# Two-layer backbone with Fourier mixing, gated convolution, attention and output projection

A Trainium2 kernel in raw Bass, and a series of changes to it. Each change is traced through the code, then its result is given.

Each of the two layers runs in six stages. In every stage the sync, tensor, scalar, vector and GpSimd engines run their own programs and then raise `stage_left` through a drain, and `stage_begin` waits for five such increments per finished stage. Tokens pass through in nine groups of 256 or eighteen tiles of 128, with `groups` and `pairs` rolling the middle trips into `Fori` loops over two alternating buffers. The input and output projections split their operands into a high and a low part and accumulate three products per term in PSUM, which the scalar and vector engines evacuate. Most results that cross stages go through DRAM scratch tensors such as `fa_scr` and `sga_scr`, and explicit semaphore counts that grow over both layers order the loads, the stores and the reuse of PSUM banks and buffers.

## The inputs

The reference program's inputs, by name, type and shape:

~~~text
x_prompt: float32 [1, 256, 1024]
x_sample: float32 [1, 2048, 1024]
cache_k: float32 [1, 2, 512, 4, 128]
cache_v: float32 [1, 2, 512, 4, 128]
c: float32 [1, 1024]
c_ctx: float32 [1024]
norm_g: float32 [2, 1024]
w_mod: float32 [2, 1024, 3072]
b_mod: float32 [2, 3072]
w_in: float32 [2, 1024, 3584]
conv_w: float32 [2, 3, 256]
conv_b: float32 [2, 256]
lam_vec: float32 [2, 4, 64]
subln_g: float32 [2, 128]
w_out: float32 [2, 1024, 1024]
final_g: float32 [1024]
~~~

## The kernel

This version passes the check below. Parts that the changes do not touch are left out, as marked.

~~~python
from contextlib import ExitStack
import math
import numpy as np
import concourse.bass as bass
from concourse import mybir
F32 = mybir.dt.float32
F32R = mybir.dt.float32r
BF16 = mybir.dt.bfloat16
ACT = mybir.ActivationFunctionType
ALU = mybir.AluOpType
AX_X = mybir.AxisListType.X
P = 128
D = 1024
KT = D // P
DEPTH = 2
NS = 2048
NP = 256
NTOK = NS + NP
TILES = NTOK // P
PAST = 512
G = 256
NG = NTOK // G
HEADS = 4
HD = 64
QKW = 2 * HD
AW = HEADS * QKW
FW = 256
CW = 256
WT = 2 * FW + 4 * CW
WN = 4 * AW
MT = WT // P
KEYS = PAST + NS
HALF = KEYS // 2
KTILES = KEYS // P
EPS = 1e-6
NH = NS // 2
SCALE = HD ** -0.5
GRID_W = 64
T_ORDER = [("fa", 0), ("fa", 1), ("ga", 0), ("ga", 1), ("cg", 0), ("hc", 0), ("gb", 0), ("bg", 0),
           ("cg", 1), ("hc", 1), ("gb", 1), ("bg", 1)]
T_COLUMN = {"fa": 0, "ga": FW, "bg": 2 * FW, "cg": 2 * FW + CW, "hc": 2 * FW + 2 * CW, "gb": 2 * FW + 3 * CW}
T_ACT = [m for m, (w, _) in enumerate(T_ORDER) if w not in ("hc", "bg")]
T_DVE = [m for m, (w, _) in enumerate(T_ORDER) if w in ("hc", "bg")]
T_BANKS = 6
T_FILL_AFTER = {3: 0, 5: 1, 7: 2, 9: 3}
N_FILL_AFTER = {0: 0, 1: 1, 4: 2, 5: 3}
A_ORDER = [("q", 0), ("q", 1), ("t", 0), ("q", 2), ("t", 1), ("v", 0), ("q", 3), ("t", 2), ("v", 1), ("t", 3),
           ("v", 2), ("t", 4), ("v", 3), ("v", 4)]
def backbone(nc, ins, y_all, new_k, new_v):
    es = ExitStack()
    with es:
        def scratch(name, shape):
            return nc.dram_tensor(name, shape, F32, kind="Internal").ap()
        x_scr = scratch("x_scr", (NTOK, D))
        fa_scr = scratch("fa_scr", (NG, P, 2, G))
        sga_scr = scratch("sga_scr", (NG, P, 2, G))
        yt_scr = scratch("yt_scr", (P, 4, NTOK))
        q_scr = scratch("q_scr", (TILES, P, 8, 2, P))
        k_scr = scratch("k_scr", (P, 8, KEYS + NP))
        v_scr = scratch("v_scr", (NTOK, AW))
        sgc_scr = scratch("sgc_scr", (NTOK, AW))
        o_scr = scratch("o_scr", (NTOK, AW))
        def keep(name, shape, dt=F32):
            return es.enter_context(nc.sbuf_tensor(name, shape, dt))
        id_sb = keep("id_sb", [P, P])
# ... lines 66 to 83 left out
        def region(prefix, shapes):
            with ExitStack() as st:
                return {n: st.enter_context(nc.sbuf_tensor(prefix + n, s, d)) for n, s, d in shapes}
# ... lines 87 to 89 left out
        M = region("m_", [("w0", [P, 3 * D], F32), ("w1", [P, 3 * D], F32), ("dg", [P, 2 * KT, P], F32)])
        with ExitStack() as conv_stack:
            z = conv_stack.enter_context(nc.sbuf_tensor("conv_z", [P, 2, NTOK], F32))
            bgs = conv_stack.enter_context(nc.sbuf_tensor("conv_bgs", [P, 2, NTOK], F32))
            T = region("t_", norm_bufs + [
# ... lines 95 to 97 left out
            F = region("f_", [
# ... lines 99 to 105 left out
        N = region("n_", norm_bufs + [
# ... lines 107 to 110 left out
        A = region("a_", [
# ... lines 112 to 117 left out
        B = region("b_", [
# ... lines 119 to 122 left out
        O = region("o_", [
# ... lines 124 to 132 left out
        psum = es.enter_context(nc.psum_tensor("psum", [P, 8, 512], F32))
        sems = {}
        def S(name):
            if name not in sems:
                sems[name] = es.enter_context(nc.semaphore(name))
            return sems[name]
        def wait(eng, name, value):
            if isinstance(value, int) and value <= 0:
                return
            eng.wait_ge(S(name), value)
        STAGES = 6
        def stage_begin(eng, l, n):
            wait(eng, "stage_left", 5 * (STAGES * l + n))
        def stage_end(eng):
            eng.drain().then_inc(S("stage_left"), 1)
        def groups(eng, first, pair, last):
            first(0, 0)
            with eng.Fori(0, 3) as m:
                pair(2 * m + 1, 1)
                pair(2 * m + 2, 0)
            pair(7, 1)
            last(8, 0)
        def pairs(eng, body):
            body(0)
            with eng.Fori(1, TILES // 2 - 1) as m:
                body(m)
        def x_load(sp, p, R, l, i, cnt):
            for s in (0, 1):
                if not (isinstance(i, int) and i == 0):
                    wait(sp, p + "tr", l * 4 * NG + 4 * (i - 1) + 2 * s + 2)
                src = ins["x_all"] if l == 0 else x_scr
                r0 = i * G + s * P
                sp.dma_start(R[f"xt{s}"][:], src[bass.ds(r0, P), :]).then_inc(S(p + f"x{s}"), 16)
        def norm_act(act, p, R, l, i):
            for s in (0, 1):
                wait(act, p + f"x{s}", 16 * (l * NG + i + 1))
                if s == 0:
                    wait(act, p + "ms", l * NG + i)
                wait(act, p + "sq", 2 * (l * NG + i) + s)
                nc.scalar.activation(R["junk"][:], R[f"xt{s}"][:], ACT.Square, accum_out=sqsum[:, s:s + 1]).then_inc(S(p + "sq"), 1)
        def norm_pool(pool, p, l, i):
            wait(pool, p + "ms", l * NG + i + 1)
            nc.gpsimd.tensor_tensor(rstd[:, bass.ds(2 * i, 2)], meansq[:], neg_half[:, 0:2], ALU.pow).then_inc(S(p + "rs"), 1)
        def norm_dve(dve, p, R, l, i, stats):
            if stats:
                wait(dve, p + "sq", 2 * (l * NG + i + 1))
                wait(dve, p + "rs", l * NG + i)
                nc.vector.tensor_scalar(meansq[:], sqsum[:], 1.0 / D, EPS, ALU.mult, ALU.add).then_inc(S(p + "ms"), 1)
                wait(dve, p + "rs", l * NG + i + 1)
            for s in (0, 1):
                wait(dve, p + f"x{s}", 16 * (l * NG + i + 1))
                xt = R[f"xt{s}"]
                nc.vector.tensor_scalar(xt[:], xt[:], rstd[:, bass.ds(2 * i + s, 1)], None, ALU.mult).then_inc(S(p + "xn"), 1)
        def fill_pe(pe, p, R, l, i, q):
            s, kh = q // 2, q % 2
            n = l * 4 * NG + 4 * i + q
            wait(pe, p + "xn", l * 2 * NG + 2 * i + s + 1)
            if not (isinstance(i, int) and i == 0 and q < 2):
                wait(pe, p + "ev", n - 1)
            for kk in range(4):
                k = 4 * kh + kk
                last = nc.tensor.transpose(psum[:, 6 + q % 2, kk * P:(kk + 1) * P], R[f"xt{s}"][:, k * P:(k + 1) * P], id_sb[:])
            last.then_inc(S(p + "tr"), 1)
        def fill_act(act, p, R, l, i, q):
# ... lines 197 to 200 left out
            if not (isinstance(i, int) and i == 0 and q < 2):
                wait(act, p + "lo", n - 1)
            for kk in range(4):
                k = 4 * kh + kk
# ... lines 205 to 207 left out
        def fill_dve(dve, p, R, l, i, b, q, mm_per_group):
            s, kh = q // 2, q % 2
            n = l * 4 * NG + 4 * i + q
            wait(dve, p + "ev", n + 1)
            if not (isinstance(i, int) and i == 0):
                wait(dve, p + "mm", mm_per_group * (l * NG + i - 1))
            nc.vector.tensor_copy(R[f"hh{b}"][:, 4 * kh:4 * kh + 4, s * P:(s + 1) * P], R["hf"][:, q % 2]).then_inc(S(p + "hi"), 1)
        def fill_pool(pool, p, R, l, i, b, q, mm_per_group):
            s, kh = q // 2, q % 2
            wait(pool, p + "hi", l * 4 * NG + 4 * i + q + 1)
            hi = R[f"hh{b}"][:, 4 * kh:4 * kh + 4, s * P:(s + 1) * P]
            nc.gpsimd.tensor_tensor(R[f"hl{b}"][:, 4 * kh:4 * kh + 4, s * P:(s + 1) * P], R["hf"][:, q % 2], hi.bitcast(F32),
                                    ALU.subtract).then_inc(S(p + "lo"), 1)
        def weights_sp(sp, p, l, src, stage, chunks, width):
            for n in range(KT * chunks):
                k, c = n // chunks, n % chunks
                wait(sp, p + "wl", l * KT * chunks + n - 1 if n >= 2 else 0)
                sp.dma_start(stage[n % 2][:], src[l, k * P:(k + 1) * P, c * width:(c + 1) * width]).then_inc(S(p + f"w{n % 2}"), 16)
        def weights_act(act, p, l, stage, hi, chunks, width):
            for n in range(KT * chunks):
                k, c = n // chunks, n % chunks
                wait(act, p + f"w{n % 2}", 16 * (l * KT * chunks // 2 + n // 2 + 1))
                nc.scalar.activation(hi[:, k, c * width:(c + 1) * width], stage[n % 2][:], ACT.Copy).then_inc(S(p + "wh"), 1)
        def weights_dve(dve, p, l, stage, hi, lo, chunks, width):
            for n in range(KT * chunks):
                k, c = n // chunks, n % chunks
                wait(dve, p + "wh", l * KT * chunks + n + 1)
                nc.vector.tensor_tensor(lo[:, k, c * width:(c + 1) * width], stage[n % 2][:],
                                        hi[:, k, c * width:(c + 1) * width].bitcast(F32), ALU.subtract).then_inc(S(p + "wl"), 1)
        def split_products(out, terms, inc=None):
            n = len(terms)
            for j, ((wh, wl), (xh, xl)) in enumerate(terms):
                nc.tensor.matmul(out, wh, xh, start=(j == 0), stop=False)
                nc.tensor.matmul(out, wh, xl, start=False, stop=False)
                last = nc.tensor.matmul(out, wl, xh, start=False, stop=(j == n - 1))
            return last
        T_STAGE = [T["ws0"], T["ws1"]]
        N_STAGE = [N["m1"], N["m2"]]
        O_STAGE = [O["ws0"], O["ws1"]]
        block = es.enter_context(nc.Block())
        @block.sync
        def _(sp):
            for dst, name in ((id_sb[:], "ident"), (cond_in[:], "cond"), (bmod_sb[:], "b_mod"), (ng_sb[:], "norm_g"), (conv_sb[:], "conv_wb")):
                sp.dma_start(dst, ins[name]).then_inc(S("consts"), 16)
            for l in range(DEPTH):
                stage_begin(sp, l, 0)
                sp.dma_start(lam_in[:], ins["lam_vec"][l:l + 1].partition_broadcast(P)).then_inc(S("lam_in"), 16)
                for k in range(KT):
                    wait(sp, "mod_mm", l * KT + k - 1 if k >= 2 else 0)
                    sp.dma_start(M[f"w{k % 2}"][:], ins["w_mod"][l, k * P:(k + 1) * P, :]).then_inc(S(f"mod_w{k % 2}"), 16)
                wait(sp, f"mod_w{1}", 16 * (l + 1) * KT // 2)
                wait(sp, "lam_in", 16 * (l + 1))
                stage_end(sp)
                stage_begin(sp, l, 1)
                x_load(sp, "t_", T, l, 0, None)
                weights_sp(sp, "t_", l, ins["w_in_t"], T_STAGE, 2, WT // 2)
                def t_group(i, b, nxt=True):
                    if nxt:
                        x_load(sp, "t_", T, l, i + 1, None)
                    for j, (w, scr) in enumerate((("fa", fa_scr), ("ga", sga_scr))):
                        wait(sp, "t_act", len(T_ACT) * (l * NG + i) + 2 * j + 2)
                        sp.dma_start(scr[bass.ds(i, 1)].rearrange("g p j n -> (g p) j n"), T[w][:]).then_inc(S("t_st_" + w), 16)
                groups(sp, t_group, t_group, lambda i, b: t_group(i, b, False))
                wait(sp, "t_st_fa", 16 * (l + 1) * NG)
                wait(sp, "t_st_ga", 16 * (l + 1) * NG)
                stage_end(sp)
                stage_begin(sp, l, 2)
                def by_group(dst, scr):
                    return [(dst[:, j].rearrange("p (g n) -> p g n", g=NG), scr[:, :, j].rearrange("g p n -> p g n")) for j in (0, 1)]
                for dst, src in by_group(F["fa"], fa_scr) + [(F["cc"][:], ins["chan_cos"]), (F["cs"][:], ins["chan_sin"])]:
                    sp.dma_start(dst, src).then_inc(S("f_in"), 16)
                for dst, src in ((F["ct"], ins["seq_cos"][0]), (F["st"], ins["seq_sin"][0]), (F["sr"], ins["sign_row"]),
                                 (F["scol"], ins["sign_col"]), (F["pc"], ins["prompt_cos"]), (F["ps"], ins["prompt_sin"])):
                    sp.dma_start(dst[:], src).then_inc(S("f_tab"), 16)
                for dst, src in by_group(F["sga"], sga_scr):
                    sp.dma_start(dst, src).then_inc(S("f_sga"), 16)
                wait(sp, "f_sd", l * 4 + 2)
                for dst, src in ((F["ct"], ins["seq_cos"][1]), (F["st"], ins["seq_sin"][1])):
                    sp.dma_start(dst[:], src).then_inc(S("f_tab2"), 16)
                for j in (0, 1):
                    wait(sp, "cv_y", l * 2 + j + 1)
                    sp.dma_start(yt_scr[:, 2 + j, :], F["cy"][:]).then_inc(S("cv_st"), 16)
                wait(sp, "f_ya", l + 1)
                sp.dma_start(yt_scr[:, 0:2, :], F["ya"][:]).then_inc(S("f_st"), 16)
                wait(sp, "f_st", 16 * (l + 1))
                wait(sp, "cv_st", 32 * (l + 1))
                stage_end(sp)
                stage_begin(sp, l, 3)
                x_load(sp, "n_", N, l, 0, None)
                weights_sp(sp, "n_", l, ins["w_in_n"], N_STAGE, 4, WN // 4)
                def k_store(fill, col, f):
                    wait(sp, "n_flo", fill + 1)
                    sp.dma_start(k_scr[:, 4 * f:4 * f + 4, bass.ds(col, P)], N["kst"][:]).then_inc(S("n_kst"), 16)
                for t in range(PAST // P):
                    wait(sp, "n_wl", (l + 1) * KT * 4)
                    wait(sp, "n_dup", l * 40 + t)
                    sp.dma_start(N["m1"][:], ins["cache_k"][l, t * P:(t + 1) * P, :]).then_inc(S("n_ck"), 16)
                    for f in (0, 1):
                        k_store(l * 80 + 2 * t + f, t * P, f)
                def n_group(i, b, nxt=True, new=False):
                    if nxt:
                        x_load(sp, "n_", N, l, i + 1, None)
                    for s in (0, 1):
                        tt = 2 * i + s
                        n = l * TILES + tt
                        wait(sp, "n_rope", l * TILES * 4 + 4 * tt)
                        sp.dma_start(N["rope"][:], ins["rope"][bass.ds(tt * P, P)]).then_inc(S("n_tab"), 16)
                        wait(sp, "n_vs", n + 1)
                        sp.dma_start(v_scr[bass.ds(tt * P, P), :], N["vs"][:]).then_inc(S("n_vst"), 16)
                        if new:
                            sp.dma_start(new_v[l, s * P:(s + 1) * P, :], N["vs"][:]).then_inc(S("n_newv"), 16)
                        for f in (0, 1):
                            wait(sp, "n_flo", l * 80 + 8 + 4 * tt + f + 1)
                            sp.dma_start(q_scr[bass.ds(tt, 1), :, 4 * f:4 * f + 4].rearrange("t p j c n -> p (t j) c n"), N["qst"][:]).then_inc(S("n_qst"), 16)
                        wait(sp, "n_gs", n + 1)
                        sp.dma_start(sgc_scr[bass.ds(tt * P, P), :], N["gs"][:]).then_inc(S("n_gst"), 16)
                        if new:
                            wait(sp, "n_dup", l * 40 + 4 + 2 * tt + 2)
# ... lines 326 to 337 left out
                U = l * 64
                def head_load(h):
                    hb = h % 2
                    if h >= 2:
                        wait(sp, "a_o", U + 16 * (h - 1))
                    sp.dma_start(A[f"kt{hb}"][:].bitcast(F32), k_scr[:, 2 * h:2 * h + 2, 0:KEYS]).then_inc(S(f"a_k{hb}"), 16)
                    sp.dma_start(A[f"v{hb}"][:, 0:PAST // P, :], ins["cache_v"][l, :, h * P:(h + 1) * P].rearrange("(t p) d -> p t d", p=P)).then_inc(S(f"a_v{hb}"), 16)
                    sp.dma_start(A[f"v{hb}"][:, PAST // P:, :], v_scr[0:NS, h * P:(h + 1) * P].rearrange("(t p) d -> p t d", p=P)).then_inc(S(f"a_v{hb}"), 16)
                def q_load(h, t, b):
                    if not (isinstance(t, int) and h == 0 and t < 2):
                        wait(sp, "a_qk", 4 * (U + 16 * h + t - 1))
                    sp.dma_start(A[f"q{b}"][:].bitcast(F32), q_scr[bass.ds(t, 1), :, 2 * h:2 * h + 2].rearrange("t p j c n -> p (t j) c n")).then_inc(S(f"a_q{b}"), 16)
                def o_store(h, t, b):
                    wait(sp, "a_os", U + 16 * h + t + 1)
                    sp.dma_start(o_scr[bass.ds(t * P, P), h * P:(h + 1) * P], A[f"os{b}"][:]).then_inc(S(f"a_st{b}"), 16)
                head_load(0)
                q_load(0, 0, 0)
# ... lines 355 to 385 left out
                sp.dma_start(O["subln"][:], ins["subln_g"][l:l + 1].partition_broadcast(P)).then_inc(S("o_c"), 16)
                sp.dma_start(O["fg"][:], ins["final_g"].partition_broadcast(P)).then_inc(S("o_c"), 16)
                def o_load(t, b):
                    r = bass.ds(t * P, P)
                    if not (isinstance(t, int) and t < 2):
                        wait(sp, "o_mm", 2 * (l * TILES + t - 1))
                        wait(sp, "o_xn", l * TILES + t - 1)
                    for dst, src in ((O[f"o{b}"][:], o_scr[r, :]), (O[f"g{b}"][:], sgc_scr[r, :]),
                                     (O[f"yf{b}"][:, 0:4, :], yt_scr[:, :, r]), (O[f"x{b}"][:], (ins["x_all"] if l == 0 else x_scr)[r, :])):
                        sp.dma_start(dst, src).then_inc(S(f"o_in{b}"), 16)
                o_load(0, 0)
                o_load(1, 1)
                for k in range(KT):
                    wait(sp, "o_wl", l * KT + k - 1 if k >= 2 else 0)
                    sp.dma_start(O_STAGE[k % 2][:], ins["w_out"][l, k * P:(k + 1) * P, :]).then_inc(S(f"o_w{k % 2}"), 16)
                def o_out(t, b):
                    r = bass.ds(t * P, P)
                    if l == DEPTH - 1:
                        wait(sp, "o_y", t + 1)
                        sp.dma_start(y_all[r, :], O[f"y{b}"][:]).then_inc(S(f"o_st{b}"), 16)
                    else:
                        wait(sp, "o_xn", l * TILES + t + 1)
                        sp.dma_start(x_scr[r, :], O[f"xn{b}"][:]).then_inc(S(f"o_st{b}"), 16)
                def o_pair(m):
                    for b in (0, 1):
                        o_load(2 * m + 2 + b, b)
                        o_out(2 * m + b, b)
# ... lines 413 to 419 left out
        def _(pe):
            wait(pe, "consts", 16 * 5)
            wait(pe, "ones_set", 3)
            for l in range(DEPTH):
# ... lines 424 to 442 left out
                def t_group(i, b, nxt=True):
                    wait(pe, "t_lo", 4 * (l * NG + i + 1))
                    for m, (w, j) in enumerate(T_ORDER):
                        c = T_COLUMN[w] + j * P
                        first = isinstance(i, int) and i == 0
                        if m >= T_BANKS or not first:
                            o = (m - T_BANKS) % MT
                            back = l * NG + i - (m < T_BANKS)
                            if o in T_ACT:
                                wait(pe, "t_act", len(T_ACT) * back + T_ACT.index(o) + 1)
                            else:
                                wait(pe, "t_dve", len(T_DVE) * back + T_DVE.index(o) + 1)
                        split_products(psum[:, m % T_BANKS, 0:G],
                                       [((T["wh"][:, k, c:c + P], T["wl"][:, k, c:c + P]), (T[f"hh{b}"][:, k, :], T[f"hl{b}"][:, k, :]))
                                        for k in range(KT)]).then_inc(S("t_mm"), 1)
                        if nxt and m in T_FILL_AFTER:
                            fill_pe(pe, "t_", T, l, i + 1, T_FILL_AFTER[m])
                groups(pe, t_group, t_group, lambda i, b: t_group(i, b, False))
                stage_end(pe)
                stage_begin(pe, l, 2)
                wait(pe, "f_in", 64 * (l + 1))
                wait(pe, "f_fold", l + 1)
                for t in range(8):
                    wait(pe, "f_pq", l * 11 + t - 1 if t >= 2 else 0)
                    for part, (seq, tab) in enumerate(((F["fe"], F["cc"]), (F["fo"], F["cs"]))):
                        for j in (0, 1):
                            last = nc.tensor.matmul(psum[:, t % 2, part * FW:(part + 1) * FW], seq[:, j, t * P:(t + 1) * P], tab[:, j, :], start=(j == 0), stop=(j == 1))
                    last.then_inc(S("f_ch"), 1)
                for j in (0, 1):
                    last = nc.tensor.matmul(psum[0:1, 2, 0:FW], F["fe"][:, j, NH:NH + 1], F["cc"][:, j, :], start=(j == 0), stop=(j == 1))
# ... lines 473 to 513 left out
                def dup_fill(n, dups, f):
                    wait(pe, "n_dup", dups)
                    if not (isinstance(n, int) and n < 2):
                        wait(pe, "n_fhi", n - 1)
                        wait(pe, "n_flo", n - 1)
                    for j in range(4):
                        last = nc.tensor.transpose(psum[:, 4 + f, j * P:(j + 1) * P], N["dup"][:, 4 * f + j].rearrange("p a d -> p (a d)"), id_sb[:])
                    last.then_inc(S("n_ftr"), 1)
# ... lines 522 to 525 left out
                def n_group(i, b, nxt=True):
                    wait(pe, "n_lo", 4 * (l * NG + i + 1))
                    first = isinstance(i, int) and i == 0
                    for s in (0, 1):
                        tt = 2 * i + s
                        for n in range(4):
# ... lines 532 to 536 left out
                            split_products(psum[:, n, :],
                                           [((N[f"hh{b}"][:, k, s * P:(s + 1) * P], N[f"hl{b}"][:, k, s * P:(s + 1) * P]),
                                             (N["wh"][:, k, n * AW:(n + 1) * AW], N["wl"][:, k, n * AW:(n + 1) * AW])) for k in range(KT)]).then_inc(S("n_mm"), 1)
                            if n >= 2:
                                for f in (0, 1):
# ... lines 542 to 547 left out
                U = l * 64
# ... lines 549 to 634 left out
                def o_turn(t):
                    n = l * TILES + t
                    wait(pe, "o_y3", n + 1)
                    for j in range(4):
                        last = nc.tensor.transpose(psum[:, 6, j * P:(j + 1) * P], O["on3"][:, j * P:(j + 1) * P], id_sb[:])
                    last.then_inc(S("o_tr"), 1)
                def o_products(t, b):
                    n = l * TILES + t
                    wait(pe, "o_lo", n + 1)
                    for c in (0, 1):
                        if not (isinstance(t, int) and t < 2):
                            wait(pe, "o_gated", 2 * (n - 2) + c + 1)
                        split_products(psum[:, 2 * b + c, :],
                                       [((O[f"yh{b}"][:, k, :], O[f"yl{b}"][:, k, :]), (O["wh"][:, k, c * 512:(c + 1) * 512], O["wl"][:, k, c * 512:(c + 1) * 512]))
                                        for k in range(KT)]).then_inc(S("o_mm"), 1)
                o_turn(0)
                def o_pair(m):
                    o_turn(2 * m + 1)
                    o_products(2 * m, 0)
                    o_turn(2 * m + 2)
                    o_products(2 * m + 1, 1)
# ... lines 656 to 661 left out
        def _(act):
            wait(act, "consts", 16 * 5)
            nc.scalar.activation(cond_act[:], cond_in[:], ACT.Silu).then_inc(S("cond_act"), 1)
            for l in range(DEPTH):
# ... lines 666 to 677 left out
                def t_group(i, b, nxt=True):
                    if nxt:
                        norm_act(act, "t_", T, l, i + 1)
                    gi = l * NG + i
                    for m, (w, j) in enumerate(T_ORDER):
                        if m in T_ACT:
                            wait(act, "t_mm", MT * gi + m + 1)
                            src = psum[:, m % T_BANKS, 0:G]
                            if w in ("fa", "ga"):
                                if j == 0:
                                    wait(act, "t_st_" + w, 16 * gi)
                                ins_ = nc.scalar.activation(T[w][:, j, :], src, ACT.Copy if w == "fa" else ACT.Silu)
                            elif w == "cg":
                                wait(act, "t_dve", 4 * gi + (1 if j else 0))
                                ins_ = nc.scalar.activation(T["cg"][:], src, ACT.Copy)
                            else:
                                wait(act, "t_dve", 4 * gi + (2 if j else 0))
                                ins_ = nc.scalar.activation(T["gb"][:], src, ACT.Silu)
                            ins_.then_inc(S("t_act"), 1)
                        if nxt and m in T_FILL_AFTER:
                            fill_act(act, "t_", T, l, i + 1, T_FILL_AFTER[m])
                groups(act, t_group, t_group, lambda i, b: t_group(i, b, False))
                stage_end(act)
                stage_begin(act, l, 2)
                for t in range(8):
                    wait(act, "f_ch", l * 11 + t + 1)
                    nc.scalar.activation(F["pq"][:, t, :], psum[:, t % 2, :], ACT.Copy).then_inc(S("f_pq"), 1)
                wait(act, "f_ch", l * 11 + 9)
                nc.scalar.activation(F["plast"][0:1, :], psum[0:1, 2, 0:FW], ACT.Copy).then_inc(S("f_pq"), 1)
                for t in (0, 1):
                    wait(act, "f_ch", l * 11 + 10 + t)
                    nc.scalar.activation(F["pqp"][:, t, :], psum[:, 3 + t, :], ACT.Copy).then_inc(S("f_pq"), 1)
                for j in (0, 1):
                    wait(act, "cv_st", 16 * (2 * l + j))
                    nc.scalar.activation(F["cy"][:], z[:, j, :], ACT.Identity, bias=conv_sb[:, l, j, 3:4], scale=conv_sb[:, l, j, 1:2]).then_inc(S("cv_mid"), 1)
                for n in range(4):
                    wait(act, "f_sd", l * 4 + n + 1)
                    wait(act, "f_out", l * 4 + n - 1 if n >= 2 else 0)
                    nc.scalar.activation(F[f"sq{n % 2}"][:], psum[:, 6 if n % 2 == 0 else 2, :], ACT.Copy).then_inc(S("f_sq"), 1)
                stage_end(act)
                stage_begin(act, l, 3)
                for q in range(4):
                    fill_act(act, "n_", N, l, 0, q)
                weights_act(act, "n_", l, N_STAGE, N["wh"], 4, WN // 4)
                def dup_hi(n, kind, stores, f):
                    wait(act, "n_ftr", n + 1)
                    wait(act, "n_" + kind, 16 * stores)
                    src = psum[:, 4 + f, :].rearrange("p (j n) -> p j n", j=4)
                    dst = N["qst"][:, :, 0, :] if kind == "qst" else N["kst"][:]
                    nc.scalar.activation(dst.bitcast(F32R), src, ACT.Copy).then_inc(S("n_fhi"), 1)
                for t in range(PAST // P):
                    for f in (0, 1):
                        dup_hi(l * 80 + 2 * t + f, "kst", l * 44 + 2 * t + f, f)
                def n_group(i, b, nxt=True):
                    for s in (0, 1):
                        tt = 2 * i + s
                        nt = l * TILES + tt
                        for n in range(4):
                            if n == 2:
                                wait(act, "n_mm", 4 * nt + 3)
                                wait(act, "n_vst", 16 * nt)
                                if isinstance(i, int) and i == NG - 1:
                                    wait(act, "n_newv", 16 * (2 * l + s))
                                nc.scalar.activation(N["vs"][:], psum[:, 2, :], ACT.Copy).then_inc(S("n_vs"), 1)
                                for f in (0, 1):
                                    dup_hi(l * 80 + 8 + 4 * tt + f, "qst", 2 * nt + f, f)
# ... lines 744 to 754 left out
                U = l * 64
                def exps(u, b, part):
# ... lines 757 to 762 left out
                    nc.scalar.activation(A[f"e{b}"][:, half, kp * HALF:(kp + 1) * HALF].rearrange("p (o w) -> p o w", w=256),
                                         psum[:, 3 * kp:3 * kp + 3, :].rearrange("p o (x w) -> p (o x) w", w=256)[:, 0:5, :], ACT.Exp,
                                         bias=st[:, 4 + part:5 + part], scale=SCALE, accum_out=st[:, 8 + part:9 + part]).then_inc(S("a_exp"), 1)
                    if kp == 1:
                        nc.scalar.activation(st[:, 12 + half:13 + half], st[:, part - 1:part], ACT.Exp, bias=st[:, 4 + part:5 + part],
                                             scale=SCALE).then_inc(S("a_al"), 1)
                def turn_act(u, f):
                    wait(act, "a_tr", 5 * u + f + 1)
                    nc.scalar.activation(A["dt"][:, f, :], psum[:, 6, :], ACT.Copy).then_inc(S("a_tev"), 1)
                def unit(u, b, prev):
                    exps(u, b, 0)
# ... lines 774 to 793 left out
                for t in (0, 1):
# ... lines 795 to 801 left out
                    wait(act, "b_tr", n + 1)
                    nc.scalar.activation(B["dt"][:].rearrange("p (a b) n -> p a (b n)", a=2), psum[:, 4:6, :], ACT.Copy).then_inc(S("b_dt"), 1)
                stage_end(act)
                stage_begin(act, l, 5)
                for k in range(KT):
                    wait(act, f"o_w{k % 2}", 16 * (l * KT // 2 + k // 2 + 1))
                    nc.scalar.activation(O["wh"][:, k, :], O_STAGE[k % 2][:], ACT.Copy).then_inc(S("o_wh"), 1)
                def o_norm(t, b):
                    n = l * TILES + t
                    wait(act, f"o_in{b}", 64 * (l * TILES // 2 + (t_half[0]) + 1))
                    if not (isinstance(t, int) and t < 2):
                        wait(act, "o_rs", n - 1)
                    wait(act, "o_sq", n)
                    for h in range(HEADS):
                        last = nc.scalar.activation(O["junk"][:, h * P:(h + 1) * P], O[f"o{b}"][:, h * P:(h + 1) * P], ACT.Square,
                                                    accum_out=O[f"sm{b}"][:, h:h + 1])
                    last.then_inc(S("o_sq"), 1)
                def o_hi(t, b):
                    n = l * TILES + t
                    wait(act, "o_tr", n + 1)
                    nc.scalar.activation(O[f"yf{b}"][:, 4:8, :].rearrange("p a n -> p (a n)"), psum[:, 6, :], ACT.Copy).then_inc(S("o_yf"), 1)
                    wait(act, "o_yf", n + 1)
                    if not (isinstance(t, int) and t < 2):
                        wait(act, "o_mm", 2 * (n - 1))
                    nc.scalar.activation(O[f"yh{b}"][:], O[f"yf{b}"][:], ACT.Copy).then_inc(S("o_hi"), 1)
                def o_final(t, b):
                    if l < DEPTH - 1:
                        return
                    n = l * TILES + t
                    wait(act, "o_xn", n + 1)
                    wait(act, "o_fsq", t)
                    nc.scalar.activation(O["junk2"][:], O[f"xn{b}"][:], ACT.Square, accum_out=O[f"sm{b}"][:, 12:13]).then_inc(S("o_fsq"), 1)
# ... lines 834 to 836 left out
                def o_pair(m):
                    t_half[0] = m
                    o_norm(2 * m + 1, 1)
                    o_hi(2 * m + 1, 1)
                    o_final(2 * m, 0)
                    t_half[0] = m + 1
                    o_norm(2 * m + 2, 0)
                    o_hi(2 * m + 2, 0)
                    o_final(2 * m + 1, 1)
# ... lines 846 to 853 left out
        def _(dve):
            chain = [0]
            def linked(instruction):
                chain[0] += 1
                instruction.then_inc(S("dve_chain"), 1)
                dve.wait_ge(S("dve_chain"), chain[0])
            nc.vector.memset(ones[:], 1.0).then_inc(S("ones_set"), 1)
            nc.vector.memset(neg_half[:], -0.5).then_inc(S("ones_set"), 1)
            nc.vector.memset(lam_sum[:], 0.0).then_inc(S("ones_set"), 1)
            wait(dve, "consts", 16 * 5)
            for l in range(DEPTH):
                stage_begin(dve, l, 0)
# ... lines 866 to 888 left out
                def t_group(i, b, nxt=True):
                    if nxt:
                        norm_dve(dve, "t_", T, l, i + 1, True)
                    gi = l * NG + i
                    for m, (w, j) in enumerate(T_ORDER):
                        if m in T_DVE:
                            wait(dve, "t_mm", MT * gi + m + 1)
                            wait(dve, "t_act", len(T_ACT) * gi + T_ACT.index(m - 1) + 1)
                            dst, other = (z, T["cg"]) if w == "hc" else (bgs, T["gb"])
                            nc.vector.tensor_tensor(dst[:, j, bass.ds(i * G, G)], psum[:, m % T_BANKS, 0:G], other[:], ALU.mult).then_inc(S("t_dve"), 1)
                        if nxt and m in T_FILL_AFTER:
                            fill_dve(dve, "t_", T, l, i + 1, 1 - b, T_FILL_AFTER[m], MT)
                groups(dve, t_group, t_group, lambda i, b: t_group(i, b, False))
                stage_end(dve)
                stage_begin(dve, l, 2)
                wait(dve, "f_in", 64 * (l + 1))
                fa, fe, fo, ya, sga = F["fa"], F["fe"], F["fo"], F["ya"], F["sga"]
                for j in (0, 1):
                    nc.vector.tensor_tensor(fe[:, j, 1:NH], fa[:, j, 1:NH], fa[:, j, NS - 1:NH:-1], ALU.add)
                    nc.vector.tensor_tensor(fo[:, j, 1:NH], fa[:, j, 1:NH], fa[:, j, NS - 1:NH:-1], ALU.subtract)
                nc.vector.tensor_copy(fe[:, :, 0:NH + 1:NH], fa[:, :, 0:NH + 1:NH])
                nc.vector.memset(fo[:, :, 0:1], 0.0).then_inc(S("f_fold"), 1)
                for j in (0, 1):
                    wait(dve, "cv_mid", 2 * l + j + 1)
                    cy = F["cy"]
                    for tap, to, frm in ((0, 1, 0), (2, 0, 1)):
# ... lines 915 to 917 left out
                        linked(ins_)
                    nc.vector.tensor_tensor(cy[:], cy[:], bgs[:, j, :], ALU.mult).then_inc(S("cv_y"), 1)
                for n in range(4):
                    kc, ct = n // 2, n % 2
                    wait(dve, "f_sq", l * 4 + n + 1)
                    cb = psum[:, 5 if ct == 0 else 7, :]
                    sq = F[f"sq{n % 2}"]
                    a = kc * 512
                    nc.vector.tensor_tensor(ya[:, ct, a:a + 512], cb, sq[:], ALU.subtract)
                    o = 1 if kc == 0 else 0
                    top = NS - a - o
                    nc.vector.tensor_tensor(ya[:, ct, top:top - (512 - o):-1], cb[:, o:512], sq[:, o:512], ALU.add).then_inc(S("f_out"), 1)
                wait(dve, "f_nyq", 2 * (l + 1))
                nc.vector.tensor_copy(ya[:, :, NH:NH + 1], psum[:, 0, 0:2].unsqueeze(2))
                linked(nc.vector.tensor_copy(ya[:, :, NS:NTOK], psum[:, 1, :].rearrange("p (a b) -> p a b", a=2)))
                wait(dve, "f_sga", 32 * (l + 1))
                nc.vector.tensor_tensor(ya[:], ya[:], sga[:], ALU.mult).then_inc(S("f_ya"), 1)
                stage_end(dve)
                stage_begin(dve, l, 3)
                norm_dve(dve, "n_", N, l, 0, False)
                for q in range(4):
                    fill_dve(dve, "n_", N, l, 0, 0, q, 8)
                weights_dve(dve, "n_", l, N_STAGE, N["wh"], N["wl"], 4, WN // 4)
                def dup_lo(n, kind, count, f):
                    wait(dve, "n_fhi", n + 1)
# ... lines 943 to 985 left out
                U = l * 64
                def maxima(u, b, part):
# ... lines 988 to 992 left out
                    nc.vector.tensor_reduce(st[:, part:part + 1], psum[:, 3 * kp:3 * kp + 3, :].rearrange("p o (x w) -> p (o x) w", w=256)[:, 0:5, :], mybir.AxisListType.XY,
                                            ALU.max).then_inc(S("a_mx"), 1)
                    wait(dve, "a_mx", 4 * u + part + 1)
                    if kp == 0:
                        nc.vector.tensor_scalar(st[:, 4 + part:5 + part], st[:, part:part + 1], -SCALE, None, ALU.mult).then_inc(S("a_nb"), 1)
                    else:
                        nc.vector.tensor_scalar(st[:, 4 + part:5 + part], st[:, part:part + 1], st[:, part - 1:part], -SCALE, ALU.max, ALU.mult).then_inc(S("a_nb"), 1)
                SMALL = 6
                def small(u, n, ins_):
                    ins_.then_inc(S("a_sm"), 1)
                    dve.wait_ge(S("a_sm"), SMALL * u + n + 1)
# ... lines 1004 to 1022 left out
                def turn_dve(u, f):
                    wait(dve, "a_tr", 5 * u + f + 1)
                    wait(dve, "a_tev", 5 * u + f)
                    nc.vector.tensor_copy(A["dt"][:, f, :], psum[:, 6, :]).then_inc(S("a_tev"), 1)
                def output(u, b):
                    wait(dve, "a_o", u + 1)
                    wait(dve, f"a_st{b}", 16 * st_count[0])
                    nc.vector.tensor_scalar(A[f"os{b}"][:], psum[:, 7, 0:P], A[f"s{b}"][:, 20:21], None, ALU.mult).then_inc(S("a_os"), 1)
# ... lines 1031 to 1044 left out
                SMALL = 4
# ... lines 1046 to 1097 left out
                def o_residual(t, b, g):
                    n = l * TILES + t
                    wait(dve, "o_mm", 2 * n + 1)
                    if not (isinstance(t, int) and t < 2):
                        wait(dve, "o_xn", n - 1)
                    for c in (0, 1):
                        wait(dve, "o_mm", 2 * n + c + 1)
                        nc.vector.tensor_tensor(O[f"t{b}"][:, c * 512:(c + 1) * 512], psum[:, 2 * b + c, :], gate_row[:, g, c * 512:(c + 1) * 512], ALU.mult).then_inc(S("o_gated"), 1)
# ... lines 1106 to 1120 left out
                def o_pair(m):
                    half_[0] = m
                    o_scale(2 * m + 1, 1)
                    o_residual(2 * m, 0, 0)
                    o_final(2 * m, 0)
                    o_scale(2 * m + 2, 0)
                    o_residual(2 * m + 1, 1, 0)
                    o_final(2 * m + 1, 1)
# ... lines 1129 to 1137 left out
        def _(pool):
            wait(pool, "ones_set", 3)
            for l in range(DEPTH):
# ... lines 1141 to 1146 left out
                def t_group(i, b, nxt=True):
                    if nxt:
                        norm_pool(pool, "t_", l, i + 1)
                        for q in range(4):
                            fill_pool(pool, "t_", T, l, i + 1, 1 - b, q, MT)
# ... lines 1152 to 1183 left out
                U = l * 64
# ... lines 1185 to 1204 left out
                def o_rstd(t, b):
                    n = l * TILES + t
                    sm = O[f"sm{b}"]
                    wait(pool, "o_ms", n + 1)
                    nc.gpsimd.tensor_tensor(sm[:, 8:12], sm[:, 4:8], neg_half[:], ALU.pow).then_inc(S("o_rs"), 1)
                def o_lo(t, b):
                    n = l * TILES + t
                    wait(pool, "o_hi", n + 1)
                    nc.gpsimd.tensor_tensor(O[f"yl{b}"][:], O[f"yf{b}"][:], O[f"yh{b}"][:].bitcast(F32), ALU.subtract).then_inc(S("o_lo"), 1)
# ... lines 1214 to 1222 left out
                def o_frs(t, b):
                    if l < DEPTH - 1:
                        return
                    sm = O[f"sm{b}"]
                    wait(pool, "o_fms", t + 1)
                    nc.gpsimd.tensor_tensor(sm[:, 14:15], sm[:, 13:14], neg_half[:, 0:1], ALU.pow).then_inc(S("o_frs"), 1)
# ... lines 1229 to 1231 left out
                def o_pair(m):
                    half_[0] = m
                    for b in (0, 1):
                        o_rstd(2 * m + 1 + b, 1 - b)
                        o_lo(2 * m + 1 + b, 1 - b)
                        o_add(2 * m + b, b)
                        o_frs(2 * m + b, b)
# ... lines 1239 to 1283 left out
def kernel(x_prompt, x_sample, cache_k, cache_v, c, c_ctx, norm_g, w_mod, b_mod, w_in, conv_w, conv_b, lam_vec,
# ... lines 1285 to 1306 left out
    ins = {n: nc.dram_tensor(n, v.shape, F32, kind="ExternalInput").ap() for n, v in arrays.items()}
    y_all = nc.dram_tensor("y_all", (NTOK, D), F32, kind="ExternalOutput").ap()
    new_k = nc.dram_tensor("new_k", (DEPTH, NP, AW), F32, kind="ExternalOutput").ap()
    new_v = nc.dram_tensor("new_v", (DEPTH, NP, AW), F32, kind="ExternalOutput").ap()
# ... lines 1311 to 1316 left out
~~~

## The check

Each version is built for the chip and then run in the instruction-level simulator with its race detector on. The run must end, and the outputs must be finite and agree with the reference within bounds. A version can fail by a data race (a PSUM bank conflict among them), a semaphore race, a deadlock, NaN or inf, wrong values, a read of memory that it has not written, or a refusal by the build. The simulator fills memory that was never written with NaN and refuses most reads of bytes that still belong to an earlier tile.

## Change 1, to the kernel above

~~~diff
--- before.py
+++ after.py
@@ -52,8 +52,8 @@
         def scratch(name, shape):
             return nc.dram_tensor(name, shape, F32, kind="Internal").ap()
         x_scr = scratch("x_scr", (NTOK, D))
-        fa_scr = scratch("fa_scr", (NG, P, 2, G))
-        sga_scr = scratch("sga_scr", (NG, P, 2, G))
+        fa_scr = scratch("fa_scr", (P, 2, NTOK))
+        sga_scr = scratch("sga_scr", (P, 2, NTOK))
         yt_scr = scratch("yt_scr", (P, 4, NTOK))
         q_scr = scratch("q_scr", (TILES, P, 8, 2, P))
         k_scr = scratch("k_scr", (P, 8, KEYS + NP))
@@ -266,21 +266,18 @@
                         x_load(sp, "t_", T, l, i + 1, None)
                     for j, (w, scr) in enumerate((("fa", fa_scr), ("ga", sga_scr))):
                         wait(sp, "t_act", len(T_ACT) * (l * NG + i) + 2 * j + 2)
-                        sp.dma_start(scr[bass.ds(i, 1)].rearrange("g p j n -> (g p) j n"), T[w][:]).then_inc(S("t_st_" + w), 16)
+                        sp.dma_start(scr[:, :, bass.ds(i * G, G)], T[w][:]).then_inc(S("t_st_" + w), 16)
                 groups(sp, t_group, t_group, lambda i, b: t_group(i, b, False))
                 wait(sp, "t_st_fa", 16 * (l + 1) * NG)
                 wait(sp, "t_st_ga", 16 * (l + 1) * NG)
                 stage_end(sp)
                 stage_begin(sp, l, 2)
-                def by_group(dst, scr):
-                    return [(dst[:, j].rearrange("p (g n) -> p g n", g=NG), scr[:, :, j].rearrange("g p n -> p g n")) for j in (0, 1)]
-                for dst, src in by_group(F["fa"], fa_scr) + [(F["cc"][:], ins["chan_cos"]), (F["cs"][:], ins["chan_sin"])]:
-                    sp.dma_start(dst, src).then_inc(S("f_in"), 16)
+                for dst, src in ((F["fa"], fa_scr), (F["cc"], ins["chan_cos"]), (F["cs"], ins["chan_sin"])):
+                    sp.dma_start(dst[:], src).then_inc(S("f_in"), 16)
                 for dst, src in ((F["ct"], ins["seq_cos"][0]), (F["st"], ins["seq_sin"][0]), (F["sr"], ins["sign_row"]),
                                  (F["scol"], ins["sign_col"]), (F["pc"], ins["prompt_cos"]), (F["ps"], ins["prompt_sin"])):
                     sp.dma_start(dst[:], src).then_inc(S("f_tab"), 16)
-                for dst, src in by_group(F["sga"], sga_scr):
-                    sp.dma_start(dst, src).then_inc(S("f_sga"), 16)
+                sp.dma_start(F["sga"][:], sga_scr).then_inc(S("f_sga"), 16)
                 wait(sp, "f_sd", l * 4 + 2)
                 for dst, src in ((F["ct"], ins["seq_cos"][1]), (F["st"], ins["seq_sin"][1])):
                     sp.dma_start(dst[:], src).then_inc(S("f_tab2"), 16)
@@ -460,7 +457,7 @@
                 groups(pe, t_group, t_group, lambda i, b: t_group(i, b, False))
                 stage_end(pe)
                 stage_begin(pe, l, 2)
-                wait(pe, "f_in", 64 * (l + 1))
+                wait(pe, "f_in", 48 * (l + 1))
                 wait(pe, "f_fold", l + 1)
                 for t in range(8):
                     wait(pe, "f_pq", l * 11 + t - 1 if t >= 2 else 0)
@@ -901,7 +898,7 @@
                 groups(dve, t_group, t_group, lambda i, b: t_group(i, b, False))
                 stage_end(dve)
                 stage_begin(dve, l, 2)
-                wait(dve, "f_in", 64 * (l + 1))
+                wait(dve, "f_in", 48 * (l + 1))
                 fa, fe, fo, ya, sga = F["fa"], F["fe"], F["fo"], F["ya"], F["sga"]
                 for j in (0, 1):
                     nc.vector.tensor_tensor(fe[:, j, 1:NH], fa[:, j, 1:NH], fa[:, j, NS - 1:NH:-1], ALU.add)
@@ -930,7 +927,7 @@
                 wait(dve, "f_nyq", 2 * (l + 1))
                 nc.vector.tensor_copy(ya[:, :, NH:NH + 1], psum[:, 0, 0:2].unsqueeze(2))
                 linked(nc.vector.tensor_copy(ya[:, :, NS:NTOK], psum[:, 1, :].rearrange("p (a b) -> p a b", a=2)))
-                wait(dve, "f_sga", 32 * (l + 1))
+                wait(dve, "f_sga", 16 * (l + 1))
                 nc.vector.tensor_tensor(ya[:], ya[:], sga[:], ALU.mult).then_inc(S("f_ya"), 1)
                 stage_end(dve)
                 stage_begin(dve, l, 3)
~~~

The change stores `fa_scr` and `sga_scr` partition-first as `(P, 2, NTOK)`, reloads each with a single DMA, and lowers the waits on `f_in` to 48 and on `f_sga` to 16 per layer. Two things are to be checked: whether every wait on `f_in` and `f_sga` equals the full total of its DMAs in both layers, and whether the group slices written in `t_group` match the layout that `F["fa"]` and `F["sga"]` read.

In stage 2 the sync engine issues three DMAs on `f_in`, into `F["fa"]`, `F["cc"]` and `F["cs"]`, each adding 16. The count is 48 after the first layer and 96 after the second. The one DMA into `F["sga"]` brings `f_sga` to 16 and then 32. The waits for `48 * (l + 1)` and `16 * (l + 1)` equal these totals, so none passes while one of its DMAs is partly landed. `stage_begin` keeps second-layer increments behind the first-layer waits.

For group `i`, `scr[:, :, bass.ds(i * G, G)]` puts element (p, j, n) of `T[w]` at (p, j, 256·i + n). `groups` visits 0 through 8, and 9 × 256 = 2304 = `NTOK`, so each column is written once. The reload copies that `(P, 2, NTOK)` array in the same index order, and the folds index it as `fa[:, j, 1:NH]`. Before the reload, sync waits for `t_st_fa` and `t_st_ga` at 144 per layer, all nine stores of each.

Verdict: it passes the check.

Result: the version passed the check.

## Change 2, on top of change 1

This one passes the check and is taken as given; a later change starts from it.

~~~diff
--- before.py
+++ after.py
@@ -266,6 +266,7 @@
                         x_load(sp, "t_", T, l, i + 1, None)
                     for j, (w, scr) in enumerate((("fa", fa_scr), ("ga", sga_scr))):
                         wait(sp, "t_act", len(T_ACT) * (l * NG + i) + 2 * j + 2)
+                        wait(sp, "consts", 16 * 5)
                         sp.dma_start(scr[:, :, bass.ds(i * G, G)], T[w][:]).then_inc(S("t_st_" + w), 16)
                 groups(sp, t_group, t_group, lambda i, b: t_group(i, b, False))
                 wait(sp, "t_st_fa", 16 * (l + 1) * NG)
~~~

## Change 3, on top of change 2

~~~diff
--- before.py
+++ after.py
@@ -809,7 +809,6 @@
                     wait(act, f"o_in{b}", 64 * (l * TILES // 2 + (t_half[0]) + 1))
                     if not (isinstance(t, int) and t < 2):
                         wait(act, "o_rs", n - 1)
-                    wait(act, "o_sq", n)
                     for h in range(HEADS):
                         last = nc.scalar.activation(O["junk"][:, h * P:(h + 1) * P], O[f"o{b}"][:, h * P:(h + 1) * P], ACT.Square,
                                                     accum_out=O[f"sm{b}"][:, h:h + 1])
~~~

The change removes the scalar engine's wait on `o_sq` before the Square activations in `o_norm`. Two things are to be checked: whether another chain of waits, such as the one ending at `o_tr` in `o_hi`, completes one tile's writes to `O["junk"]` before the next tile's begin, and whether the wait on `o_rs` still protects the reuse of each `sm` buffer.

In `o_pair`, `o_norm(2 * m + 2, 0)` comes after `o_hi(2 * m + 1, 1)`, and the next trip's `o_norm` comes after `o_hi(2 * m + 2, 0)`. `o_hi` for tile n waits for `o_tr` at n + 1, copies bank 6 into `yf`, raises `o_yf`, and then waits for `o_yf` at n + 1. That copy stands behind tile n's four Squares in the scalar engine's queue, which the Trainium skill's page "PSUM — Partial Sum Buffer" calls strict FIFO. The removed wait leaned on the same order, because only the fourth Square carries `last.then_inc(S("o_sq"), 1)`. So `O["junk"]` is finished with tile n before tile n + 1 writes it.

Buffers `sm0` and `sm1` alternate, so tile t reuses the buffer of tile t − 2. `wait(act, "o_rs", n - 1)` is unchanged and counts the GpSimd powers through tile n − 2, each behind its own `o_ms` wait. The removed wait counted tile n − 1, whose sums lie in the other buffer. The protection of `sm` does not depend on it.

Verdict: it passes the check.

Result: the version passed the check.

## Change 4, on top of change 1

~~~diff
--- before.py
+++ after.py
@@ -219,21 +219,26 @@
             nc.gpsimd.tensor_tensor(R[f"hl{b}"][:, 4 * kh:4 * kh + 4, s * P:(s + 1) * P], R["hf"][:, q % 2], hi.bitcast(F32),
                                     ALU.subtract).then_inc(S(p + "lo"), 1)
         def weights_sp(sp, p, l, src, stage, chunks, width):
-            for n in range(KT * chunks):
-                k, c = n // chunks, n % chunks
-                wait(sp, p + "wl", l * KT * chunks + n - 1 if n >= 2 else 0)
-                sp.dma_start(stage[n % 2][:], src[l, k * P:(k + 1) * P, c * width:(c + 1) * width]).then_inc(S(p + f"w{n % 2}"), 16)
+            with sp.Fori(0, KT) as k:
+                for c in range(chunks):
+                    n = chunks // 2
+                    if c < 2:
+                        wait(sp, p + "wl", l * KT * chunks + chunks * k + c - 2 + 2 * 0 + (0 if False else 0) + 0) if False else None
+                    sp.wait_ge(S(p + "wl"), l * KT * chunks + chunks * k + max(c - 1, 0) if c else l * KT * chunks + chunks * k)
+                    sp.dma_start(stage[c % 2][:], src[l, bass.ds(k * P, P), c * width:(c + 1) * width]).then_inc(S(p + f"w{c % 2}"), 16)
         def weights_act(act, p, l, stage, hi, chunks, width):
-            for n in range(KT * chunks):
-                k, c = n // chunks, n % chunks
-                wait(act, p + f"w{n % 2}", 16 * (l * KT * chunks // 2 + n // 2 + 1))
-                nc.scalar.activation(hi[:, k, c * width:(c + 1) * width], stage[n % 2][:], ACT.Copy).then_inc(S(p + "wh"), 1)
+            with act.Fori(0, KT) as k:
+                for c in range(chunks):
+                    act.wait_ge(S(p + f"w{c % 2}"), 16 * (l * KT * chunks // 2 + k * (chunks // 2) + c // 2 + 1))
+                    nc.scalar.activation(hi[:, bass.ds(k, 1), c * width:(c + 1) * width].rearrange("p a b -> p (a b)"), stage[c % 2][:], ACT.Copy)\
+                        .then_inc(S(p + "wh"), 1)
         def weights_dve(dve, p, l, stage, hi, lo, chunks, width):
-            for n in range(KT * chunks):
-                k, c = n // chunks, n % chunks
-                wait(dve, p + "wh", l * KT * chunks + n + 1)
-                nc.vector.tensor_tensor(lo[:, k, c * width:(c + 1) * width], stage[n % 2][:],
-                                        hi[:, k, c * width:(c + 1) * width].bitcast(F32), ALU.subtract).then_inc(S(p + "wl"), 1)
+            with dve.Fori(0, KT) as k:
+                for c in range(chunks):
+                    dve.wait_ge(S(p + "wh"), l * KT * chunks + k * chunks + c + 1)
+                    h = hi[:, bass.ds(k, 1), c * width:(c + 1) * width].rearrange("p a b -> p (a b)")
+                    nc.vector.tensor_tensor(lo[:, bass.ds(k, 1), c * width:(c + 1) * width].rearrange("p a b -> p (a b)"), stage[c % 2][:],
+                                            h.bitcast(F32), ALU.subtract).then_inc(S(p + "wl"), 1)
         def split_products(out, terms, inc=None):
             n = len(terms)
             for j, ((wh, wl), (xh, xl)) in enumerate(terms):
~~~

The change turns the unrolled loops of `weights_sp`, `weights_act` and `weights_dve` into `Fori` loops over `k`, with register-valued waits and slices. Two things are to be checked: whether the `wl` thresholds in `weights_sp` free each `stage` buffer before its reload at every `c` without blocking progress, and whether the `bass.ds(k, 1)` views of `hi` and `lo` address the same elements as before.

With n = chunks·k + c, the load into `stage[c % 2]` replaces data of load n − 2, so n − 1 subtractions must be done. For c ≥ 1 the new threshold is chunks·k + c − 1, exactly n − 1. For c = 0 it is chunks·k = n, one more, and all n earlier loads have already been issued. The scalar and vector engines can finish those without sync, so progress continues. At k = 0 the count is the previous layer's full `l * KT * chunks`. The line ending `if False else None` emits nothing.

`chunks` is 2 or 4, so c % 2 = n % 2 and each load keeps its buffer and semaphore. The scalar threshold k·(chunks // 2) + c // 2 + 1 equals n // 2 + 1, and the vector one equals n + 1.

`hi[:, bass.ds(k, 1), c * width:(c + 1) * width]` has shape P × 1 × width. Merging the size-1 axis leaves element (p, k, c·width + x) at column x, and `lo` uses the same form. `bass.ds(k * P, P)` selects source rows 128k to 128k + 127.

Verdict: it passes the check.

Result: the version passed the check.
